# A change to a kernel

A Trainium2 kernel in raw Bass. Each change is traced through the code before it is run; then its result is given, and at the end why.

## The inputs

From the reference program:

~~~python
D_MODEL = 1024
BATCH = 1
SEQ = 2048
DEPTH = 1
DEC_BATCH = 8
DEC_SEQ = 8
PAST_LEN = 4096
PAGE_SIZE = 128
HEAD_DIM = 64
N_HEADS = D_MODEL // HEAD_DIM
SWA_HEADS = N_HEADS // 2
GDN_HEADS = N_HEADS - SWA_HEADS
SWA_KV_HEADS = 2
GQA_GROUP = SWA_HEADS // SWA_KV_HEADS
WINDOW = 128
ATTN_SCALE = HEAD_DIM ** -0.5
GDN_DK = HEAD_DIM
GDN_DV = HEAD_DIM
CONV_W = 4
GDN_CHUNK = 64
N_GROUPS = 8
EXPERTS_PER_GROUP = 8
N_EXPERTS = N_GROUPS * EXPERTS_PER_GROUP
TOP_K_IN_GROUP = 2
D_EXPERT = D_MODEL // 4
MOE_BLOCK = 128
EPS = 1e-6
SWA_Q = SWA_HEADS * HEAD_DIM
SWA_KV = SWA_KV_HEADS * HEAD_DIM
GDN_QK = GDN_HEADS * GDN_DK
GDN_V = GDN_HEADS * GDN_DV
GDN_CONV_CH = 2 * GDN_QK + GDN_V
D_MIX = SWA_Q + GDN_V
IN_SPLITS = (SWA_Q,
             SWA_Q + SWA_KV,
             SWA_Q + 2 * SWA_KV,
             SWA_Q + 2 * SWA_KV + GDN_CONV_CH,
             SWA_Q + 2 * SWA_KV + GDN_CONV_CH + GDN_V,
             SWA_Q + 2 * SWA_KV + GDN_CONV_CH + GDN_V + GDN_HEADS)
~~~

The reference program's inputs, by name, type and shape:

~~~text
x_prompt: float32 [1, 2048, 1024]
x_sample: float32 [8, 8, 1024]
cache_swa_k: float32 [1, 8, 128, 2, 64]
cache_swa_v: float32 [1, 8, 128, 2, 64]
state_gdn_conv: float32 [1, 8, 3, 1536]
state_gdn: float32 [1, 8, 8, 64, 64]
norm_mix: float32 [1, 1024]
w_in: float32 [1, 1024, 2832]
swa_sinks: float32 [1, 8]
gdn_conv_w: float32 [1, 4, 1536]
gdn_A_log: float32 [1, 8]
gdn_dt_bias: float32 [1, 8]
gdn_norm_w: float32 [1, 64]
w_out: float32 [1, 1024, 1024]
norm_ffn: float32 [1, 1024]
w_router_group: float32 [1, 1024, 8]
b_router_group: float32 [1, 8]
w_router_expert: float32 [1, 1024, 64]
b_router_expert: float32 [1, 8, 8]
w_exp_gate: float32 [1, 64, 1024, 256]
w_exp_up: float32 [1, 64, 1024, 256]
w_exp_down: float32 [1, 64, 256, 1024]
norm_final: float32 [1024]
~~~

## The kernel

This version passes the check below. Parts that the changes do not touch are left out, as marked.

~~~python
import math
from contextlib import ExitStack
import numpy as np
import concourse.bass as bass
from concourse import mybir
F32 = mybir.dt.float32
I32 = mybir.dt.int32
U32 = mybir.dt.uint32
ALU = mybir.AluOpType
ACT = mybir.ActivationFunctionType
AX = mybir.AxisListType.X
P = 128
D = 1024
SEQ = 2048
NT = SEQ // P
# ... lines 16 to 29 left out
KC = D // P
# ... lines 31 to 145 left out
def rows(ap, i, n=P):
    return ap[bass.ds(i * P, n), :]
# ... lines 148 to 151 left out
    def after(self, eng, t, k=None):
        if t >= 0:
            here = self.short if t == SAMPLES else self.n
            lost = self.n - self.short if t > SAMPLES else 0
            eng.wait_ge(self.sem, self.n * t - lost + (here if k is None else min(k, here)))
def project_in(nc, A, S, room_out):
# ... lines 158 to 181 left out
    with Phase(nc, "p1_") as ctx:
        sb, sem = ctx.sb, ctx.sem
        on = Once(ctx)
        two = range(2)
# ... lines 186 to 233 left out
        ps = ctx.psum([P, 8, 512])
# ... lines 235 to 272 left out
        def _(sp):
            def load_x(t):
                if t >= 4:
                    turned.after(sp, t - 4 if t < 6 else t - 2)
                sp.dma_start(x_at(t)[0:n_rows(t)], rows(xp, t) if t < NT else xs).then_inc(
# ... lines 278 to 312 left out
            def store_samples():
                sp.wait_ge(on["us_ready"], 5)
                for g in range(6):
                    r = slice(g % 2 * NS, g % 2 * NS + NS)
                    for lo, hi, name, to in PIECES:
                        a, b = max(lo, 512 * g), min(hi, 512 * (g + 1))
                        if a < b:
                            src = us[r, g // 2, a - 512 * g:b - 512 * g]
                            c = slice(to + a - lo, to + b - lo)
                            dst = conv_s[:, CW - 1:, c] if name == "conv" else rows(S[name], NT, NS)[:, c]
# ... lines 323 to 365 left out
            for s in range(ST):
                cols = slice(s * SN, (s + 1) * SN)
                for n in range(NJ + 1):
# ... lines 369 to 399 left out
                    if kind == "gate":
                        t = 4 * s + k
                        freed(sp, index(s, n))
                        sp.dma_start(rows(S["z"], t), zst[t % 2][:]).then_inc(z_out[t % 2], 16)
# ... lines 404 to 410 left out
                    if n > BACK_AT:
# ... lines 412 to 418 left out
                        sp.dma_start(rows(S["kv"], tile)[:, col], kvst[at % 3]).then_inc(kv_out[at % 3], 16)
# ... lines 420 to 473 left out
        def _(act):
# ... lines 475 to 483 left out
            def evacuate_x(t):
                at = t % 4 * P
                turned.after(act, t)
                nc.scalar.copy(xt[t // 4 % 2][:, 4:8, at:at + P], ps[:, 5, :].rearrange("p (c t) -> p c t", c=4)
                               ).then_inc(xt_act.sem, 1)
            def fill(s, i, c, job):
# ... lines 490 to 495 left out
                nc.scalar.copy(ext[q % 3][:, 0:CW - 1], tails[:, c, :]).then_inc(on["tail_taken"], 1)
                acc_done.after(act, job)
                nc.scalar.copy(ext[q % 3][:, CW - 1:], ps[:, job % 4, :]).then_inc(freed_act.sem, 1)
                act.wait_ge(on["tail_taken"], q + 1)
                freed(act, job)
                nc.scalar.copy(tails[:, c, :], ext[q % 3][:, SN:]).then_inc(tail_kept.sem, 1)
# ... lines 502 to 509 left out
            def values(t, job):
# ... lines 511 to 513 left out
                nc.scalar.copy(vst[b][:], ps[:, job % 4, 0:KVH * HD])
                nc.scalar.copy(ab[:, t, :], ps[:, job % 4, KVH * HD:KVH * HD + 2 * H]).then_inc(freed_act.sem, 1)
            def back(s, k):
# ... lines 517 to 523 left out
            def turned_sample(step):
                act.wait_ge(on["s_turns"], step + 1)
                eight = ps[:, 7, :].rearrange("p (c b t) -> p c b t", b=DB, t=DT)
                if step == 0:
                    squared.after(act, NT)
                    turned.after(act, NT)
                    nc.scalar.copy(s_ext[:, 0:3, :, CW - 1:], eight[:, 0:3])
                    nc.scalar.copy(s_ext[:, 7:11, :, CW - 1:], eight[:, 3:7])
                    nc.scalar.copy(s_ak, ps[:, 7, 7 * NS:]).then_inc(on["s_turned"], 1)
                elif step == 1:
                    nc.scalar.copy(s_ext[:, 3:7, :, CW - 1:], eight[:, 0:4])
                    nc.scalar.copy(s_aq.rearrange("p (b m t) -> p m b t", b=DB, m=4), eight[:, 4:8]).then_inc(on["s_turned"], 1)
                else:
                    old = ps[:, 7, NS:NS + 6 * 48].rearrange("p (c b t u) -> p c b t u", c=6, b=DB, u=2)
                    for u in two:
                        nc.scalar.copy(s_ext[:, 6 * u:6 * u + 6, :, 0:CW - 1], old[:, :, :, :, u])
                    nc.scalar.copy(s_ext[:, 11, :, CW - 1:], eight[:, 0]).then_inc(on["s_turned"], 1)
# ... lines 541 to 546 left out
            def sample_sums():
                act.wait_ge(on["s_sums"], 1)
                nc.scalar.copy(s_root, ps[0:NS, 7, 0:2 * H]).then_inc(on["s_sums_kept"], 1)
            def sample_back():
                act.wait_ge(on["s_backs"], 1)
                nc.scalar.copy(s_kv[0:NS], ps[0:NS, 7, :]).then_inc(on["s_back_kept"], 1)
# ... lines 553 to 557 left out
            for s in range(ST):
                for n in range(NJ + 1):
# ... lines 560 to 576 left out
                    if s == ST - 1 and n in SAMPLE_AT and SAMPLE_AT[n] < 2:
# ... lines 578 to 581 left out
                        if g == 0:
                            nc.scalar.copy(us[0:NS, 0, :].rearrange("p (m a d) -> p a m d", m=4, a=2),
                                           ps[0:NS, 7, :].rearrange("p (a m d) -> p a m d", m=4, a=2)
                                           ).then_inc(on["us_ready"], 1)
                            nc.scalar.copy(us[NS:P, 0, :], ps[NS:P, 7, :]).then_inc(on["us_ready"], 1)
                        else:
                            nc.scalar.copy(us[:, 1, :], ps[:, 7, :]).then_inc(on["us_ready"], 1)
                    if kind == "conv":
                        fill(s, n, k, job)
                    if s == 0 and n == 1:
                        act.wait_ge(on["cache_turns"], 2)
                        nc.scalar.copy(y[:, 3, :], ps[:, 7, :]).then_inc(on["cache_turned"], 1)
# ... lines 594 to 597 left out
                    if n == KEEP_AT:
                        sums_done.after(act, 2 * s + 1)
                        act.wait_ge(on["sums_out"], 64 * s)
                        nc.scalar.copy(sums[:], ps[:, 6, :]).then_inc(sums_kept.sem, 1)
                    if kind == "values":
                        values(4 * s + k, job)
                    if BACK_AT < n <= BACK_AT + 4:
                        back(s, n - BACK_AT - 1)
# ... lines 606 to 614 left out
        def _(dve):
# ... lines 616 to 656 left out
            def back(s, k):
# ... lines 658 to 716 left out
            for s in range(ST):
                for n in range(NJ + 1):
# ... lines 719 to 765 left out
                    if n > BACK_AT + 4:
                        back(s, n - BACK_AT - 1)
        @block.tensor
        def _(pe):
# ... lines 770 to 804 left out
            def back(s, k):
# ... lines 806 to 887 left out
            for s in range(ST):
                xt_vec.after(pe, 4 * s + 3)
                xt_act.after(pe, 4 * s + 3)
                for n in range(NJ + 1):
# ... lines 892 to 906 left out
                    if n > BACK_AT:
                        back(s, n - BACK_AT - 1)
# ... lines 909 to 933 left out
class Signal:
    def __init__(self, sem, n, ahead=1):
        self.sem, self.n, self.ahead = sem, n, ahead
    def back(self, i, d):
        return self.n * (i + (1 + self.ahead - d))
    def before(self, i):
        return self.back(i, 1)
    def part(self, i, k):
        return self.back(i, 1) + k
    def all(self, i):
        return self.back(i, 0)
# ... lines 945 to 1035 left out
def mix_prompt(nc, A, S, O, K):
    GH, KV = H * HD, KVH * HD
    NL = len(STEPS)
    NQ, SI = NT + 1, SAMPLES
    with Phase(nc, "p3_") as ctx:
        sb, sem = ctx.sb, ctx.sem
        on = Once(ctx)
        two = range(2)
# ... lines 1044 to 1053 left out
        upto, after, ones = (sb(n, [P, P]) for n in ("upto", "after", "ones"))
# ... lines 1055 to 1083 left out
        mixt = [sb(f"mixt{b}", [P, KC, P]) for b in two]
# ... lines 1085 to 1087 left out
        hnt = sb("hnt", [P, KC, P])
        lg = K["lg"]
        place_i = sb("place_i", [P, 5, 2], I32)
        s_upto, s_after, own_seq = (sb(n, [P, k]) for n, k in (("s_upto", P), ("s_after", P), ("own_seq", DB)))
        s_keys, sink_rows = sb("s_keys", [P, 4, W + NS]), sb("sink_rows", [P, 1])
        kct, vc = sb("kct", [P, DB, W]), sb("vc", [P, DB, KV])
        s_state = sb("s_state", [P, H // 2, DB, HD])
        es, s_gt, g_own = sb("es", [P, 2 * H]), sb("s_gt", [P, H // 2, DB]), sb("g_own", [NS, DB, H])
        s_flat, pt_flat = s[:].rearrange("p h k -> p (h k)"), pt[:].rearrange("p v c j t -> p (v c j t)")
        s_s = s_flat[:, 0:4 * (W + NS)].rearrange("p (n k) -> p n k", n=4)
        s_pt, s_ptn = pt_flat[:, 0:512], pt_flat[0:NS, 512:1024]
        split2 = sb("split2", [NS, 2 * DB * HD])
        s_split = [f.rearrange("p (a b d) -> p a b d", a=2, b=DB) for f in (
            pt_flat[0:NS, 1024:], s_flat[0:NS, 1024:], split2[:], pt_flat[0:NS, 1024:])]
        e_all = oo[:].rearrange("p h d -> p (h d)")[:, 0:NT * H].rearrange("p (t h) -> p t h", t=NT)
        kct_flat, vc_flat = kct[:].rearrange("p b j -> p (b j)"), vc[:].rearrange("p b c -> p (b c)")
        keys_flat = s_keys[:].rearrange("p n k -> p (n k)")
        rank = keys_flat[:, 0:6 * NE].rearrange("p (t e) -> p t e", t=6)
        bias, route = keys_flat[:, 6 * NE:6 * NE + NR], keys_flat[:, 6 * NE + NR:6 * NE + NR + ROUTE_MIX]
        choices = [Choice(hi - lo, vc_flat[:, 0:360], vc_flat[:, 360:365], vc_flat[:, 365:410], vc_flat[:, 410:425],
                          vc_flat[:, 425:585], vc_flat[:, 585:745], kct_flat[:, 0:640], kct_flat[:, 640:1024], bias, route)
                   for lo, hi in GROUPS[0:3]]
        place_f = [vc_flat[:, 745:745 + 2 * c.n].rearrange("p (t k) -> p t k", k=2) for c in choices]
        halves = vc_flat[:, 755:1024]
        GROUP_AT, EXPERTS_AT, PLACE_AT = {8: 0, 11: 1, 14: 2}, {9: 0, 12: 1, 15: 2}, {10: 0, 13: 1, 16: 2}
# ... lines 1113 to 1120 stand in the diff
            "kq", "kv", "aq", "ak", "av", "z"))
        x_in = count("x_in", 16)
        kd_ready, r8_ready, hr_ready = (count(n) for n in ("kd_ready", "r8_ready", "hr_ready"))
        dec_ready, th_ready, vn1_ready, vn_ready, osq_ready = (count(n) for n in (
            "dec_ready", "th_ready", "vn1_ready", "vn_ready", "osq_ready"))
        far_ready, invt_ready = count("far_ready", 1, 0), count("invt_ready")
        p_ready, pn_ready = count("p_ready"), count("pn_ready", 2)
        pt_act, pt_vec, state_own = count("pt_act", 2, 1), count("pt_vec", 2, 1), count("state_own", 1, 0)
        mixt_act, hsq_ready, hnt_act, lg_ready = (count(n) for n in ("mixt_act", "hsq_ready", "hnt_act", "lg_ready"))
        r_ready, r2_ready, qs_read, o_ready, state_ready, oss_ready, mix_ready = (count(n) for n in (
            "r_ready", "r2_ready", "qs_read", "o_ready", "state_ready", "oss_ready", "mix_ready"))
        lt_ready, qk_read, qkt_ready, zs_ready = (count(n) for n in ("lt_ready", "qk_read", "qkt_ready", "zs_ready"))
        yc_ready, inv_ready, turned_ready = count("yc_ready", NL, 2), count("inv_ready", NL + 1, 3), count(
            "turned_ready", NL + 1, 3)
        masked, nmax_ready, den_ready, swa_mixed = count("masked", 2), count("nmax_ready"), count("den_ready"), count("swa_mixed")
        h_ready, hn_ready, hnt_vec = count("h_ready", 2), count("hn_ready"), count("hnt_vec")
        scored, dsum_done, kkqk_done, qs_done = count("scored", 2), count("dsum_done"), count("kkqk_done"), count("qs_done")
        limited = count("limited", 1, 0)
        yc_done, x_done = count("yc_done", NL + 2, 3), count("x_done", NL + 1, 2)
        v1_done, lv_done, v_done, kdv_done, o_done = (count(n) for n in ("v1_done", "lv_done", "v_done", "kdv_done", "o_done"))
        pt_turned, pv_done, mixt_turned, proj_done = count("pt_turned", 4, 2), count("pv_done"), count("mixt_turned"), count(
            "proj_done", 2)
        hnt_turned, lg_done = count("hnt_turned", 2), count("lg_done")
        h_out, hn_out = count("h_out", 16), count("hn_out", 16)
        w_window, w_delta = A["w_out"][0][0:GH], A["w_out"][0][GH:]
# ... lines 1146 to 1167 left out
        for name, cache, at in (("k", A["cache_swa_k"], GH), ("v", A["cache_swa_v"], GH + KV)):
            new = O[name + "_sample"][0].rearrange("b j h d -> b j (h d)")
            last = S["kp"] if name == "k" else S["av"][SEQ:SEQ + W, :]
            COPIES += [(O[name + "_prompt"][0, 0].rearrange("j h d -> j (h d)"), last),
                       (new[:, 0:W - DT], cache[0].rearrange("b j h d -> b j (h d)")[:, DT:]),
                       (new[:, W - DT:], rows(S["qkv"], NT, NS).rearrange("(b t) c -> b t c", b=DB)[:, :, at:at + KV])]
# ... lines 1174 to 1190 left out
        def _(sp):
# ... lines 1192 to 1200 left out
            def load_values(t):
# ... lines 1202 to 1205 left out
                load(kv[b][0:r].rearrange("p u h d -> p (u h d)"), rows(S["kv"], data(t), r), kv_in[b])
            def load_window(t):
# ... lines 1208 to 1210 left out
                if t == SI:
# ... lines 1212 to 1214 left out
                    load(av[b][0:NS, 0, :], rows(S["qkv"], NT, NS)[:, GH + KV:], av_in[b])
# ... lines 1216 to 1221 left out
                load(zs[b][0:r].rearrange("p h d -> p (h d)"), rows(S["z"], d, r), z_in[b])
            def load_x(t):
# ... lines 1224 to 1226 left out
                else:
                    load(x, rows(A["x_prompt"][0], data(t)), x_in.sem)
# ... lines 1229 to 1233 left out
                load(dst, src, on["third_in"])
            load_keys(1)
            load_values(1)
            load_window(1)
            load_x(0)
            sp.wait_ge(on["gate_done"], 4)
            for dst, src in WEIGHTS:
                load(dst, src, on["weights_in"])
            for dst, src in SMALL_S:
                load(dst, src, on["samples_in"])
            for dst, src in COPIES:
                sp.dma_start(dst, src).then_inc(on["copied"], 16)
            for t in range(2, NQ):
                load_keys(t)
                load_values(t)
                if t == SI + 3:
                    state_ready.after(sp, SI)
                    for a in two:
                        for m in range(H // 2):
                            sp.dma_start(O["gdn_sample"][0, :, 2 * m + a].rearrange("b k v -> k b v"),
                                         s_state[a * HD:(a + 1) * HD, m]).then_inc(on["stored_samples"], 16)
                    masked.after(sp, SI)
                    load(bias[:, 0:NG], A["b_router_group"].to_broadcast([P, NG]), on["route_in"])
                    load(bias[:, NG:].rearrange("p (g e) -> p g e", g=NG), A["b_router_expert"].to_broadcast([P, NG, EPG]),
                         on["route_in"])
                    load(route, A["c_route"][:, 0:ROUTE_MIX], on["route_in"])
                if t == NT - 3:
                    sp.wait_ge(on["gate_out"], 64)
                load_window(t)
                if t > 2:
                    load_x(t - 2)
            load_x(NQ - 2)
            load_x(NQ - 1)
            state_ready.after(sp, NQ - 1)
            for par in two:
                sp.dma_start(O["gdn_prompt"][0, 0].rearrange("(m a) k v -> a k m v", a=2)[par],
                             state[par * HD:(par + 1) * HD]).then_inc(on["stored_state"], 16)
            sp.wait_ge(on["stored_state"], 32)
            sp.wait_ge(on["stored_samples"], 16 * H)
            sp.wait_ge(on["copied"], 16 * len(COPIES))
            sp.wait_ge(K["ids_out"], 16 * 2 * GROUPS[3][0])
            for sig in (h_out, hn_out):
                sig.after(sp, NQ - 1)
        @block.gpsimd
        def _(pool):
            nc.gpsimd.memset(state[:], 0.0).then_inc(on["cleared"], 1)
            for b in two:
                nc.gpsimd.memset(invt[b][:], 0.0).then_inc(on["invt_cleared"], 1)
            pool.wait_ge(on["first_in"], FIRST_IN)
            pool.wait_ge(on["gates_in"], 16)
            def spread_gates():
                pool.wait_ge(on["samples_in"], SAMPLES_IN)
                nc.gpsimd.tensor_tensor(gt[:], bc(gates[:, NT, 0:H], [P, H, P], 2), bc(s_upto[:], [P, H, P], 1), ALU.mult
                                        ).then_inc(on["gt_ready"], 1)
            def key_decay(t):
                b = t % 2
# ... lines 1290 to 1397 left out
        def _(act):
            def four(bank):
                return ps[:, bank, :].rearrange("p (h t) -> p h t", h=4)
            def pair_decays(t):
                if t == SI:
                    qk_read.after(act, t - 1)
                    lt_ready.after(act, t - 1)
# ... lines 1405 to 1412 left out
            def far_copy(t):
# ... lines 1414 to 1417 left out
                nc.scalar.copy(yc[:].rearrange("p h e -> p (h e)"), ps[:, 0, 0:H * BL]).then_inc(far_ready.sem, 1)
            def spread_inverse(t):
# ... lines 1420 to 1422 left out
                for q in two:
                    even, odd = block_of(2 * q), block_of(2 * q + 1)
                    nc.scalar.copy(invt[b][even, :, 0:BL], turned[even])
                    nc.scalar.copy(invt[b][odd, :, BL:], turned[odd])
# ... lines 1427 to 1458 left out
                        ins.then_inc(pn_ready.sem, 1)
            def first_values(t):
                v1_done.after(act, t)
                o_done.after(act, t - 1)
                nc.scalar.copy(vn[0:HD], ps[0:HD, 4, :].rearrange("p (h d) -> p h d", h=H)).then_inc(vn1_ready.sem, 1)
            def new_values(t):
                v_done.after(act, t)
                nc.scalar.copy(vn[HD:P], ps[HD:P, 4, :].rearrange("p (h d) -> p h d", h=H)).then_inc(vn_ready.sem, 1)
            def output_squares(t):
                o_ready.after(act, t)
                oss_ready.after(act, t - 1)
                nc.scalar.activation(oo[:], o[:], ACT.Square).then_inc(osq_ready.sem, 1)
            def gate_tanh(t):
                b = t % 2
                act.wait_ge(z_in[b], use(t))
                zs_ready.after(act, t - 1)
                nc.scalar.activation(th[:], zs[b][:], ACT.Tanh, scale=0.5).then_inc(th_ready.sem, 1)
            def turned_probabilities(t, n):
                if t == SI:
                    if n == 0:
                        pt_turned.after(act, t, 1)
                        pv_done.after(act, t - 1)
                        nc.scalar.copy(s_pt, ps[:, 7, :]).then_inc(pt_act.sem, 1)
                    return
# ... lines 1483 to 1489 stand in the diff
                nc.scalar.copy(pt[:, v, :, 2 * a:2 * a + 2, :].rearrange("p c j t -> p c (j t)"),
# ... lines 1491 to 1503 stand in the diff
                r = n_rows(t)
                act.dma_start(rows(S["h"], data(t), r), h[t % 2][0:r]).then_inc(h_out.sem, 16)
                hr_ready.after(act, t - 1)
                hn_out.after(act, t - 1)
                hnt_turned.after(act, t - 1)
                nc.scalar.activation(hn[:].rearrange("p c q -> p (c q)"), h[t % 2][:], ACT.Square, accum_out=hss[:]).then_inc(hsq_ready.sem, 1)
            def turned_hn(t):
                hn_ready.after(act, t)
                r = n_rows(t)
                act.dma_start(rows(S["hn"], data(t), r), hn[0:r].rearrange("p c q -> p (c q)")).then_inc(hn_out.sem, 16)
                hnt_turned.after(act, t)
                lg_done.after(act, t - 1)
                nc.scalar.copy(hnt[:, 4:8, :], four(3)).then_inc(hnt_act.sem, 1)
            def logits(t):
                lg_done.after(act, t)
                if t >= GROUPS[2][0]:
                    act.wait_ge(on["shifted"], 1 if t < GROUPS[2][1] else 2)
                if t == SI - 3:
                    nc.scalar.activation(es[:], ps[:, 2, P:P + 2 * H], ACT.Exp)
                    for a in two:
                        hp = slice(a * HD, (a + 1) * HD)
                        ins = nc.scalar.activation(s_gt[hp], ps[hp, 2, 2 * P:2 * P + DB * H].rearrange(
                            "p (b m a) -> p a m b", b=DB, a=2)[:, a], ACT.Exp)
                    ins.then_inc(on["s_exps"], 1)
                nc.scalar.copy(lg_of(t), ps[:, 2, 0:NR]).then_inc(lg_ready.sem, 1)
            def counts(g):
# ... lines 1530 to 1533 left out
                nc.scalar.copy(keys_flat[:, 0:size], ps[:, 3, 0:size]).then_inc(on["counted"], 1)
            def exponents(g):
                act.wait_ge(on["shifted"], g + 1)
                nc.scalar.activation(choices[g].ex, choices[g].ex, ACT.Exp).then_inc(on["exps"], 1)
            def sample_products():
                act.wait_ge(on["s_products"], 1)
                oss_ready.after(act, SI - 1)
                for a in two:
                    hp = slice(a * HD, (a + 1) * HD)
                    ins = nc.scalar.copy(s_prod[hp].rearrange("p c m t -> p (c m t)"), ps[hp, 4 + a, :])
                ins.then_inc(on["s_prod_ready"], 1)
            for dst, src in FIRST:
                act.dma_start(dst[:], src).then_inc(on["first_in"], 16)
            for dst, src in SECOND:
                act.dma_start(dst[:], src).then_inc(on["second_in"], 16)
            act.wait_ge(on["gates_done"], 1)
            flat = "p t h -> p (t h)"
            nc.scalar.activation(e_up[:].rearrange(flat), ps[:, 0, 0:NT * H], ACT.Exp).then_inc(on["e_ready"], 1)
            act.wait_ge(on["left_ready"], 1)
            nc.scalar.activation(e_left[:], e_left[:], ACT.Exp).then_inc(on["e_ready"], 1)
            nc.scalar.activation(e_all[:].rearrange(flat), ps[:, 5, 0:NT * H], ACT.Exp).then_inc(on["e_all_ready"], 1)
            act.wait_ge(on["e_all_ready"], 1)
            e_tot = e_all[:].rearrange("p t (m a) -> p a t m", a=2)
            nc.scalar.copy(gtot[0:HD], e_tot[0:HD, 0])
            nc.scalar.copy(gtot[HD:P], e_tot[HD:P, 1]).then_inc(on["e_ready"], 1)
            last_gates(0)
            pair_decays(0)
            last_gates(1)
# ... lines 1562 to 1575 stand in the diff
                    layer_square(t - 2)
                if t == SI:
                    sample_products()
                if back:
                    turned_mix(t - 1)
                gate_tanh(t)
                first_values(t)
                if t in PLACE_AT:
# ... lines 1584 to 1593 stand in the diff
                turned_probabilities(t, 2)
                if front:
                    spread_inverse(t + 1)
                    far_copy(t + 1)
                    spread_corner(t + 1)
                if t + 2 < NQ:
                    pair_decays(t + 2)
                if t in GROUP_AT:
                    exponents(GROUP_AT[t])
            turned_mix(NQ - 1)
            layer_square(NQ - 2)
            turned_hn(NQ - 2)
            layer_square(NQ - 1)
            logits(NQ - 2)
            turned_hn(NQ - 1)
            logits(NQ - 1)
        @block.vector
        def _(dve):
            tt, stt = nc.vector.tensor_tensor, nc.vector.scalar_tensor_tensor
            def odd_even(t):
                return t.rearrange("p (m a) d -> p a m d", a=2)
            kkqk = ps[:, 0:4, :].rearrange("p a b -> p (a b)").rearrange("p (a m c t) -> p a m c t", a=2, m=4, c=2)
            def lower(t):
                b = t % 2
                kkqk_done.after(dve, t)
# ... lines 1619 to 1623 left out
                ins.then_inc(lt_ready.sem, 1)
# ... lines 1625 to 1630 left out
            def query_keys(t):
                b = t % 2
                o_done.after(dve, t - 2)
                tt(odd_even(qkt[b][:]), kkqk[:, :, :, 1, :], odd_even(dec[:]), ALU.mult).then_inc(qk_read.sem, 1)
            def causal(t):
                b = t % 2
                qk_read.after(dve, t)
# ... lines 1638 to 1732 left out
            def mask(t, g):
# ... lines 1734 to 1738 left out
                if t == SI:
                    if g == 0:
                        dve.wait_ge(on["samples_in"], SAMPLES_IN)
                    stt(s_s[:, 2 * g:2 * g + 2, :], ps[:, 6 + g, 0:2 * (W + NS)].rearrange("p (n k) -> p n k", n=2), ATT,
                        s_keys[:, 2 * g:2 * g + 2, :], ALU.mult, ALU.add).then_inc(masked.sem, 1)
                    return
                stt(s[:, 4 * g:4 * g + 4, :], banks.rearrange("p a (j k) -> p (a j) k", j=2), ATT,
                    bc((band if t else band0)[:], [P, 4, 2 * W], 1), ALU.mult, ALU.add).then_inc(masked.sem, 1)
            def maxima(t):
                masked.after(dve, t)
# ... lines 1749 to 1756 left out
                    dve.wait_ge(on["max_own"], 3 * t + 3)
                    nc.vector.tensor_scalar(sm8[:, 0:4], nm8[:, 0:4], sink_rows[:], None, ALU.add).then_inc(nmax_ready.sem, 1)
                    return
                nc.vector.tensor_reduce(m8[:], s[:], AX, ALU.max).then_inc(on["max_own"], 1)
                dve.wait_ge(on["max_own"], 3 * t + 1)
                tt(m8[:], m8[:], sinks[:], ALU.max).then_inc(on["max_own"], 1)
                dve.wait_ge(on["max_own"], 3 * t + 2)
                nc.vector.tensor_scalar_mul(nm8[:], m8[:], -1.0).then_inc(on["max_own"], 1)
                den_ready.after(dve, t - 1)
                tt(sm8[:], sinks[:], m8[:], ALU.subtract).then_inc(nmax_ready.sem, 1)
            def denominators(t):
                p_ready.after(dve, t)
                pn_ready.after(dve, t - 1)
                some = slice(0, 4 if t == SI else H)
                tt(den8[:, some], sum8[:, some], sm8[:, some], ALU.add).then_inc(on["den_own"], 1)
                dve.wait_ge(on["den_own"], t + 1)
                nc.vector.reciprocal(den8[:, some], den8[:, some]).then_inc(den_ready.sem, 1)
            def turned_probabilities(t, n):
                if t == SI:
                    if n == 1:
                        pt_turned.after(dve, t, 2)
                        pv_done.after(dve, t - 1)
                        nc.vector.tensor_copy(s_ptn, ps[0:NS, 4, :]).then_inc(pt_vec.sem, 1)
                    return
# ... lines 1781 to 1793 stand in the diff
                        ins = nc.vector.tensor_copy(mixt[t % 2][:, 2 * a:2 * a + 2, 0:NS].rearrange("p j (b t) -> p j b t", b=DB),
                                                    heads[:, a])
                    ins.then_inc(swa_mixed.sem, 1)
                    return
                nc.vector.tensor_copy(mixt[t % 2][:, 0:4, :], ps[:, 7, :].rearrange("p (m t) -> p m t", m=4)
                                      ).then_inc(swa_mixed.sem, 1)
            def layer_sum(t, n):
                cols = slice(512 * n, 512 * (n + 1))
                x_in.after(dve, t)
                h_out.after(dve, t - 2)
                hsq_ready.after(dve, t - 2)
                hn_ready.after(dve, t - 2)
                proj_done.after(dve, t, n + 1)
                tt(h[t % 2][:, cols], ps[:, 7 - n, :], x[:, cols], ALU.add).then_inc(h_ready.sem, 1)
            def layer_norm(t):
                hr_ready.after(dve, t)
                hn_out.after(dve, t - 1)
                hnt_turned.after(dve, t - 1)
                hsq_ready.after(dve, t)
                stt(hn[:].rearrange("p c q -> p (c q)"), h[t % 2][:], hr[:], gain[:], ALU.mult, ALU.mult).then_inc(hn_ready.sem, 1)
            def turned_hn(t):
                hnt_turned.after(dve, t, 1)
                lg_done.after(dve, t - 1)
                nc.vector.tensor_copy(hnt[:, 0:4, :], ps[:, 2, :].rearrange("p (c t) -> p c t", c=4)
                                      ).then_inc(hnt_vec.sem, 1)
# ... lines 1819 to 1824 left out
            def shift_logits(g):
                lo, hi = GROUPS[g]
                if g == 0:
                    pv_done.after(dve, SI)
                    masked.after(dve, SI)
# ... lines 1830 to 1869 left out
            for t in range(NQ):
                front, back, far = t + 1 < NQ, t > 0, t > 1
# ... lines 1872 to 1895 left out
                if back:
# ... lines 1897 to 1953 left out
        def _(pe):
            mm, tr = nc.tensor.matmul, nc.tensor.transpose
            def pair_sums(t):
                qk_read.after(pe, t - 1)
                lt_ready.after(pe, t - 1)
# ... lines 1959 to 1982 left out
            def diagonal_blocks(t):
                qk_read.after(pe, t)
                lt_ready.after(pe, t)
# ... lines 1986 to 2065 left out
            def new_values(t, part):
                b = t % 2
                top, low = slice(0, HD), slice(HD, P)
                if part == 0:
                    invt_ready.after(pe, t)
                    r_ready.after(pe, t)
                    masked.after(pe, t)
# ... lines 2073 to 2079 left out
                        ins = mm(ps[top, 4, cols], invt[b][top, k, :], r[top, k, :], start=True, stop=True)
                    elif part == 1:
                        ins = mm(ps[low, 4, cols], lt[b][top, k, low], vn[top, k, :], start=True, stop=True)
                    else:
                        ins = mm(ps[low, 4, cols], invt[b][low, k, :], r[low, k, :], start=True, stop=True)
                ins.then_inc((v1_done, lv_done, v_done)[part].sem, 1)
            def state_and_output(t):
                b = t % 2
                kd_ready.after(pe, t)
                vn_ready.after(pe, t)
                for k in range(0 if t == SI else H):
                    ins = mm(ps[half_of(k), 5, (k // 2) * HD:(k // 2 + 1) * HD], kd[b][:, k, :], vn[:, k, :],
                             start=True, stop=True)
                if t == SI:
                    sample_kdv(0)
                else:
                    ins.then_inc(kdv_done.sem, 1)
                qkt_ready.after(pe, t)
                for k in range(H):
                    ins = mm(ps[:, 4, k * HD:(k + 1) * HD], qkt[b][:, k, :], vn[:, k, :], start=True, stop=True)
                ins.then_inc(o_done.sem, 1)
            def scores(t, g):
                b = t % 2
                if g == 0:
                    pe.wait_ge(aq_in[b], use(t))
# ... lines 2105 to 2110 stand in the diff
                    flat = aq[b][:].rearrange("p m t -> p (m t)")
                    for d in range(4 * g, 4 * g + 4):
                        for v in two:
                            row, at = 64 * (d % 2) + 32 * v, d // 2 % 2 * (W + NS)
                            mm(ps[row:row + 32, 6 + g, at:at + W], flat[half_of(v), 32 * d:32 * d + 32], kct[half_of(v), d, :],
                               start=True, stop=True)
                            ins = mm(ps[row:row + 32, 6 + g, at + W:at + W + NS], flat[half_of(v), 32 * d:32 * d + 32],
                                     ak[b][half_of(v), 0, 0:NS], start=True, stop=True)
                    ins.then_inc(scored.sem, 1)
                    return
                for j in two:
                    for a in two:
                        ins = mm(ps[:, (4 if g else 6) + a, j * 256:(j + 1) * 256], aq[b][half_of(a), 2 * g + j, :],
                                 ak[b][half_of(a), 0 if g == a else 1, :], start=True, stop=True)
                ins.then_inc(scored.sem, 1)
            def turn_probabilities(t, n):
                if t == SI:
                    if n == 0:
                        pn_ready.after(pe, t)
                        h_ready.after(pe, t - 1, 1)
                    elif n == 1:
                        o_ready.after(pe, t)
                    else:
                        return
                    for k in range(4):
# ... lines 2136 to 2167 left out
                                     s_pt[:, 64 * d + 32 * v:64 * d + 32 * v + 32], start=False, stop=(d == DB - 1))
                    ins.then_inc(pv_done.sem, 1)
                    return
                for c in two:
                    for v in two:
                        ins = mm(ps[half_of(v), 7, :], av[b][:, c, half_of(v)], pt[:, v, c].rearrange("p m t -> p (m t)"),
                                 start=(c == 0), stop=(c == 1))
                ins.then_inc(pv_done.sem, 1)
            def turn_mix(t):
                mix_ready.after(pe, t)
                if t < NQ - 1:
                    masked.after(pe, t + 1, 2 if t + 1 == SI else 1)
                for c in range(4):
                    ins = tr(ps[:, 6, c * P:(c + 1) * P], mix[:, c * P:(c + 1) * P], ident[:])
                ins.then_inc(mixt_turned.sem, 1)
            def project(t, piece):
                n, first = piece // 4, 2 * (piece % 4)
                if piece == 0:
                    swa_mixed.after(pe, t)
                elif piece == 2:
                    mixt_act.after(pe, t)
                for c in (first, first + 1):
                    ins = mm(ps[:, 7 - n, :], mixt[t % 2][:, c, :], w_out[:, c, n * 512:(n + 1) * 512],
                             start=(c == 0), stop=(c == KC - 1))
                if piece % 4 == 3:
# ... lines 2193 to 2198 stand in the diff
                if p % 4 == 3:
                    ins.then_inc(on["gate_done"], 1)
            def turn_hn(t):
                hn_ready.after(pe, t)
                qk_read.after(pe, min(t + 3, NQ - 1))
                lt_ready.after(pe, min(t + 3, NQ - 1))
                lg_ready.after(pe, t - 1)
                if t + 2 in PLACE_AT:
                    pe.wait_ge(on["counted"], PLACE_AT[t + 2] + 1)
                for a in two:
                    for c in range(4):
                        ins = tr(ps[:, 2 + a, c * P:(c + 1) * P], hn[:, 4 * a + c, :], ident[:])
                    ins.then_inc(hnt_turned.sem, 1)
            def logits(t):
                hnt_vec.after(pe, t)
                hnt_act.after(pe, t)
                for c in range(KC):
                    ins = mm(ps[:, 2, 0:NR], hnt[:, c, :], w_route[:, c, :], start=(c == 0), stop=(c == KC - 1))
                if t == SI - 3:
                    pe.wait_ge(on["g_own_ready"], 1)
                    mm(ps[:, 2, P:P + H], s_upto[:], gates[:, NT, 0:H], start=True, stop=True)
                    mm(ps[:, 2, P + H:P + 2 * H], s_after[:], gates[:, NT, 0:H], start=True, stop=False)
                    mm(ps[:, 2, P + H:P + 2 * H], ident[:], gates[:, NT, 2 * H:], start=False, stop=True)
                    ins = mm(ps[:, 2, 2 * P:2 * P + DB * H], ones[0:NS, :], g_own[:].rearrange("p b h -> p (b h)"),
                             start=True, stop=True)
                ins.then_inc(lg_done.sem, 1)
            def counts(t):
                pe.wait_ge(on["both_ready"], PLACE_AT[t] + 1)
                qk_read.after(pe, min(t + 1, NQ - 1))
                lt_ready.after(pe, min(t + 1, NQ - 1))
                earlier(mm, ps[:, 3, :], choices[PLACE_AT[t]], upto, ones).then_inc(on["counts_done"], 1)
            for p in range(3):
                gate_piece(p)
            pe.wait_ge(on["first_in"], FIRST_IN)
            pe.wait_ge(on["gates_in"], 16)
            for bank, m in ((0, upto), (1, after), (5, ones), (6, upto)):
                ins = mm(ps[:, bank, 0:NT * H].rearrange("p (t h) -> p t h", t=NT), m[:], gates[:, 0:NT, 0:H],
                         start=True, stop=True)
            ins.then_inc(on["gates_done"], 1)
            pe.wait_ge(on["g_cols_ready"], 1)
            mm(ps[:, 4, 0:P], g_cols[:].rearrange("p n t k -> p (n t k)"), upto[:], start=True, stop=True
               ).then_inc(on["g_rows_done"], 1)
            gate_piece(3)
            pe.wait_ge(on["g_rows_ready"], 1)
            pair_sums(0)
            pe.wait_ge(on["g_sum_ready"], 2)
            gate_piece(4)
            pe.wait_ge(on["e_ready"], 3)
            key_products(0)
            gate_piece(5)
# ... lines 2249 to 2264 stand in the diff
                state_products(t)
                scores(t, 0)
                if front:
                    key_products(t + 1)
                scores(t, 1)
                if t == SI:
                    turn_products()
                if back:
                    turn_mix(t - 1)
                if t == 1:
                    pe.wait_ge(on["weights_in"], WEIGHTS_IN)
                    pe.wait_ge(on["weights_scaled"], 1)
# ... lines 2277 to 2285 stand in the diff
                    diagonal_blocks(t + 1)
# ... lines 2287 to 2297 stand in the diff
                if front:
# ... lines 2299 to 2304 stand in the diff
                    sample_kdv(1)
                turn_probabilities(t, 0)
                turn_probabilities(t, 1)
                if front:
                    level_products(t + 1, 2)
                if far:
                    logits(t - 2)
                if front:
                    level_update(t + 1, 2)
                if t == SI:
                    sample_kdv(2)
                if back:
                    project(t - 1, 5)
                if front:
                    level_products(t + 1, 3)
                turn_probabilities(t, 2)
                turn_probabilities(t, 3)
                if front:
                    level_update(t + 1, 3)
                if t == SI:
                    sample_kdv(3)
                if back:
                    project(t - 1, 6)
                window_output(t)
                if front:
# ... lines 2330 to 2334 left out
                if back:
# ... lines 2336 to 2353 left out
def moe(nc, A, S, O, K):
# ... lines 2355 to 2362 left out
    with Phase(nc, "p5_") as ctx:
        sb, sem = ctx.sb, ctx.sem
        on = Once(ctx)
# ... lines 2366 to 2371 left out
        two = range(2)
# ... lines 2373 to 2434 left out
        ps = ctx.psum([P, 8, 512])
# ... lines 2436 to 2455 left out
        def _(sp):
# ... lines 2457 to 2467 left out
            def load_weights(j, e, b):
                sp.wait_ge(gu_done.sem, gu_done.back(j, R))
# ... lines 2470 to 2472 left out
                sp.wait_ge(down_done.sem, down_done.back(j, R))
# ... lines 2474 to 2491 left out
            with sp.Fori(NE - R, total, R) as i:
                for b in ring:
                    e = sp.value_load(owner[0:1, bass.ds(2 * (i + (b + R - NE)), 1)], min_val=0, max_val=NE - 1)
                    q = sp.value_load(owner[0:1, bass.ds(2 * (i + (b + 2 * R - NE)) + 1, 1)], min_val=0, max_val=NE * PLACES)
                    sp.wait_ge(homes_own.sem, homes_own.back(i + (b + R - NE), R))
# ... lines 2497 to 2517 left out
            def store(t):
                sp.wait_ge(on["out_ready"], t + 1)
                sp.dma_start(rows(yp, t) if t < NT else ys, out[t % OB][0:n_rows(t)]).then_inc(stored[t % OB], 16)
# ... lines 2521 to 2528 left out
        def _(pool):
            def gather(j, b):
                pool.wait_ge(xt_ready.sem, xt_ready.back(j, R))
# ... lines 2532 to 2542 left out
            def gather_listed(j, b, arrived):
                ts, tt = nc.gpsimd.tensor_scalar, nc.gpsimd.tensor_tensor
                pool.wait_ge(xt_ready.sem, xt_ready.back(j, R))
# ... lines 2546 to 2631 left out
        def _(act):
            act.wait_ge(on["shifted"], 1)
            nc.scalar.activation(last.ex, last.ex, ACT.Exp).then_inc(on["exps"], 1)
            def gate(j, b):
                act.wait_ge(gu_done.sem, gu_done.all(j))
                act.wait_ge(mid_ready.sem, mid_ready.back(j, 2))
                nc.scalar.activation(th[b], ps[:, 2 + b, 0:DE], ACT.Tanh, scale=0.5).then_inc(th_ready.sem, 1)
            def evacuate_y(j, b, sent):
                act.wait_ge(down_done.sem, down_done.all(j))
                act.wait_ge(y_out[b], sent)
                nc.scalar.copy(y[b][:, 512:], ps[:, 1 if b else 6, :]).then_inc(y_act.sem, 1)
# ... lines 2643 to 2683 left out
        def _(dve):
# ... lines 2685 to 2753 left out
            def turn_x(j, b, bx, x_count):
                dve.wait_ge(x_in[bx], x_count)
                dve.wait_ge(gu_done.sem, gu_done.back(j, 2))
                nc.vector.transpose(xt[b].rearrange("p c (g r) -> p g c r", g=4), x[bx].rearrange("p (g a c) -> p g c a", g=4, c=KC)
                                    ).then_inc(xt_ready.sem, 1)
            def gate(j, b):
                dve.wait_ge(th_ready.sem, th_ready.all(j))
                dve.wait_ge(midt_ready.sem, midt_ready.back(j, 2))
# ... lines 2762 to 2770 left out
            def turn_mid(j, b):
                dve.wait_ge(mid_ready.sem, mid_ready.all(j))
                dve.wait_ge(down_done.sem, down_done.back(j, 2))
# ... lines 2774 to 2819 left out
        def _(pe):
# ... lines 2821 to 2837 left out
            def gate_up(j, b, bw, arrived):
                pe.wait_ge(xt_ready.sem, xt_ready.all(j))
                pe.wait_ge(mid_ready.sem, mid_ready.back(j, 2))
# ... lines 2841 to 2845 left out
            def down(j, b, bw, arrived):
                pe.wait_ge(midt_ready.sem, midt_ready.all(j))
                pe.wait_ge(down_in[bw], arrived)
                for n in two:
                    pe.wait_ge(y_act.sem if n else y_vec.sem, y_vec.back(j, 2))
# ... lines 2851 to 2905 left out
    S = scratch(nc)
# ... lines 2907 to 2942 left out
~~~

## The check

Each version is built for the chip and then run in the instruction-level simulator with its race detector on. The run must end, and the outputs must be finite and agree with the reference within bounds. A version can fail by a data race, a semaphore race, a deadlock, NaN or inf, wrong values, a read of memory that it has not written, or a refusal by the build. The simulator fills memory that was never written with NaN and refuses most reads of bytes that still belong to an earlier tile.

## Change 1, to the kernel above

~~~diff
--- before.py
+++ after.py
@@ -1113,8 +1113,9 @@
         SEND_AT = {10: (0, 0, 5), 11: (0, 5, 10), 13: (1, 0, 5), 14: (1, 5, 10), 16: (2, 0, 6)}
         def lg_of(t):
             return lg[:, t % 10, :]
-        GATE_BANK = [7, 6, 5, 4]
-        z_last = pt_flat.rearrange("p (j n) -> p j n", j=4)
+        GATE_BANK = [7, 6, 6, 3]
+        z_last = [pt_flat[:, 0:512], pt_flat[:, 512:1024]] + [mixt[1][:, 4 * j:4 * j + 4, :].rearrange("p c n -> p (c n)")
+                                                              for j in two]
         s_prod = oo[:].rearrange("p h d -> p (h d)").rearrange("p (c m t) -> p c m t", c=2, m=4)
         ps = ctx.psum([P, 8, 512], "ps")
         kq_in, kv_in, aq_in, ak_in, av_in, z_in = ([sem(f"{n}{b}_in") for b in two] for n in (
@@ -1483,7 +1484,7 @@
                 pt_turned.after(act, t, n + 1)
                 pv_done.after(act, t - 1)
                 if t == 0:
-                    act.wait_ge(on["gate_out"], 64)
+                    act.wait_ge(on["gate_out"], 32)
                 if t == SI + 1:
                     kdv_done.after(act, SI)
                 v, a = n // 2, n % 2
@@ -1491,13 +1492,15 @@
                                ps[:, PT_BANK[n], :].rearrange("p (c u) -> p c u", c=2)).then_inc(pt_act.sem, 1)
             def last_gates(j):
                 act.wait_ge(on["gate_done"], j + 1)
-                nc.scalar.copy(z_last[:, j, :], ps[:, GATE_BANK[j], :]).then_inc(on["gate_kept"], 1)
+                nc.scalar.copy(z_last[j], ps[:, GATE_BANK[j], :]).then_inc(on["gate_kept"], 1)
             def store_gates(j):
                 act.wait_ge(on["gate_kept"], j + 1)
-                act.dma_start(rows(S["z"], NT - 4 + j), z_last[:, j, :]).then_inc(on["gate_out"], 16)
+                act.dma_start(rows(S["z"], NT - 4 + j), z_last[j]).then_inc(on["gate_out"], 16)
             def turned_mix(t):
                 mixt_turned.after(act, t)
                 proj_done.after(act, t - 2)
+                if t == 1:
+                    act.wait_ge(on["gate_out"], 64)
                 nc.scalar.copy(mixt[t % 2][:, 4:8, :], four(6)).then_inc(mixt_act.sem, 1)
             def layer_square(t):
                 h_ready.after(act, t)
@@ -1562,14 +1565,10 @@
             pair_decays(1)
             for j in two:
                 store_gates(j)
-            last_gates(2)
             act.wait_ge(on["invt_cleared"], 2)
             spread_inverse(0)
-            last_gates(3)
             far_copy(0)
             spread_corner(0)
-            for j in (2, 3):
-                store_gates(j)
             for t in range(NQ):
                 front, back, far = t + 1 < NQ, t > 0, t > 1
                 if far:
@@ -1584,10 +1583,17 @@
                     counts(PLACE_AT[t])
                 probabilities(t)
                 new_values(t)
+                if t == 0:
+                    last_gates(2)
                 if far:
                     turned_hn(t - 2)
                 normalize(t)
+                if t == 0:
+                    last_gates(3)
                 output_squares(t)
+                if t == 0:
+                    for j in (2, 3):
+                        store_gates(j)
                 turned_probabilities(t, 0)
                 if far:
                     logits(t - 2)
@@ -1781,13 +1787,15 @@
                 pt_turned.after(dve, t, n + 1)
                 pv_done.after(dve, t - 1)
                 if t == 0:
-                    dve.wait_ge(on["gate_out"], 64)
+                    dve.wait_ge(on["gate_out"], 32)
                 v, a = n // 2, n % 2
                 nc.vector.tensor_copy(pt[:, v, :, 2 * a:2 * a + 2, :].rearrange("p c j t -> p c (j t)"),
                                       ps[:, PT_BANK[n], :].rearrange("p (c u) -> p c u", c=2)).then_inc(pt_vec.sem, 1)
             def window_output(t):
                 pv_done.after(dve, t)
                 proj_done.after(dve, t - 2)
+                if t == 1:
+                    dve.wait_ge(on["gate_out"], 64)
                 if t == SI:
                     heads = ps[:, 7, 0:4 * NS].rearrange("p (b j a t) -> p a j b t", b=DB, j=2, a=2)
                     for a in two:
@@ -2105,6 +2113,8 @@
                     pe.wait_ge(ak_in[b], use(t))
                     h_ready.after(pe, t - 2)
                     swa_mixed.after(pe, t - 1)
+                    if t == 1:
+                        pe.wait_ge(on["gate_kept"], 4)
                 elif t != SI:
                     qs_read.after(pe, t)
                 if t == SI:
@@ -2193,6 +2203,11 @@
                     ins.then_inc(proj_done.sem, 1)
             def gate_piece(p):
                 j, first = p // 4, 2 * (p % 4)
+                if p == 8:
+                    masked.after(pe, 0)
+                if p == 12:
+                    qk_read.after(pe, 1)
+                    lt_ready.after(pe, 1)
                 for c in (first, first + 1):
                     ins = mm(ps[:, GATE_BANK[j], :], x_last[:, c, j * P:(j + 1) * P], w_gate[:, c, :],
                              start=(c == 0), stop=(c == KC - 1))
@@ -2249,16 +2264,14 @@
             pe.wait_ge(on["second_in"], SECOND_IN)
             diagonal_blocks(0)
             pair_sums(1)
-            gate_piece(6)
             for n in range(NL):
                 level_products(0, n)
-                gate_piece(7 + 2 * n)
+                if n in (0, 2):
+                    gate_piece(6 + n // 2)
                 level_update(0, n)
-                gate_piece(8 + 2 * n)
             far_products(0)
-            gate_piece(15)
             far_update(0)
-            pe.wait_ge(on["gate_kept"], 4)
+            pe.wait_ge(on["gate_kept"], 2)
             pe.wait_ge(on["cleared"], 1)
             for t in range(NQ):
                 front, back, far = t + 1 < NQ, t > 0, t > 1
@@ -2277,9 +2290,14 @@
                 if back:
                     project(t - 1, 0)
                     project(t - 1, 1)
+                else:
+                    gate_piece(8)
+                    gate_piece(9)
                 new_values(t, 0)
                 if back:
                     project(t - 1, 2)
+                else:
+                    gate_piece(10)
                 if t in PLACE_AT:
                     counts(t)
                 if front:
@@ -2287,11 +2305,17 @@
                 new_values(t, 1)
                 if back:
                     project(t - 1, 3)
+                else:
+                    gate_piece(11)
                 if front:
                     level_products(t + 1, 0)
+                if not back:
+                    gate_piece(12)
                 new_values(t, 2)
                 if far:
                     turn_hn(t - 2)
+                if not back:
+                    gate_piece(13)
                 if front:
                     level_update(t + 1, 0)
                 state_and_output(t)
@@ -2299,6 +2323,9 @@
                     level_products(t + 1, 1)
                 if back:
                     project(t - 1, 4)
+                else:
+                    gate_piece(14)
+                    gate_piece(15)
                 if front:
                     level_update(t + 1, 1)
                 if t == SI:
~~~

### Trace

1. Hunks in order.
- H1: `GATE_BANK` goes from [7, 6, 5, 4] to [7, 6, 6, 3]. `z_last` becomes two 512-column slices of `pt_flat` plus `mixt[1][:, 0:4]` and `mixt[1][:, 4:8]`.
- H2, H6: the ACT and DVE `turned_probabilities` at t = 0 wait for `gate_out` 32 instead of 64.
- H3: `last_gates` and `store_gates` use `z_last[j]`; `turned_mix(1)` waits for `gate_out` 64.
- H4, H5: `last_gates(2)`, `last_gates(3)`, `store_gates(2)` and `store_gates(3)` move from the ACT prologue into trip t = 0.
- - H6 also: DVE `window_output(1)` waits for `gate_out` 64.
- - H7: PE `scores(1, 0)` waits for `gate_kept` 4.
- - H8: `gate_piece(8)` waits for `masked` of tile 0; `gate_piece(12)` waits for `qk_read` and `lt_ready` of tile 1.
- - H9: the PE prologue keeps pieces 0 to 7 and ends on `gate_kept` 2.
- - H10 to H12: pieces 8 to 15 go into trip t = 0.

2. Shapes and piece counts. `mixt[1][:, 4j:4j+4, :]` is [128, 4, 128], contiguous, 512 columns, which matches one bank. Before the change the prologue ran pieces `7 + 2n`, `8 + 2n` and then 15, which gives NL = 4. Now n = 0 gives piece 6 and n = 2 gives piece 7. Pieces 0 to 5 are unchanged and 8 to 15 follow in trip 0. All sixteen run once, in order, so `gate_done` counts 1 to 4 for j = 0 to 3. No allocation is added.

3. The `gate_out` semaphore. Four DMAs on the ACT queue each add 16. The new waits are for 32, by ACT and DVE at t = 0, and they must mean that stores 0 and 1, which read `pt_flat[:, 0:1024]`, have landed.
- ACT order in trip 0: `output_squares(0)`, `store_gates(2)`, `store_gates(3)`, then `turned_probabilities(0, 0)` with `act.wait_ge(on["gate_out"], 32)`.
- So all four DMAs are issued before ACT reaches its wait for 32.
- Is there a wait on `gate_out` between stores 0, 1 and stores 2, 3? `store_gates` has only `act.wait_ge(on["gate_kept"], j + 1)`. The printed `last_gates`, `new_values`, `output_squares`, `first_values` and `gate_tanh` hold none.
- The other printed waits on `gate_out` are 64 in `turned_mix(1)`, 64 in `window_output(1)`, 64 on SP at t = 13, and the DVE 32. None of them precedes stores 2 and 3.
- Does the DVE wait for 32 come before store 2 through another chain? DVE `turned_probabilities(0, 1)` first does `pt_turned.after(dve, 0, 2)`. It then increments `pt_vec`, which no printed ACT line waits on ahead of the stores. ACT's stores need only `gate_kept` and `o_ready(0)`, and PE `state_and_output(0)` comes before `turn_probabilities(0, 0)`. The chain does not exist.
- The Trainium skill, "DMA: Bandwidth & Descriptors", states that HWDGE completion is not in issue order. It also warns that with DMAs in flight on one semaphore, a later DMA's increments can fill the count for an earlier one.
- The value 32 can therefore be met by stores 0 and 1, or by any mix that includes stores 2 and 3. The old value 64 was the total of all four and had only one meaning.
- Finding: a wait that different increments can meet. Behind it lies a write-after-read on `pt` against stores 0 and 1.

4. Bank 6 for j = 2, writers and readers before it.
- j = 1 in bank 6 is copied by `last_gates(1)`; PE's `pe.wait_ge(on["gate_kept"], 2)` precedes the loop.
- `scores(0, 0)` writes banks 6 and 7, since `(4 if g else 6) + a`. DVE `mask` reads them, and `masked.after(pe, 0)` at p = 8 covers both halves.
- `turn_mix` is skipped at t = 0. Pieces 8 to 11 accumulate with `start=(c == 0)`, and between them `new_values` writes bank 4.
- The banks of `diagonal_blocks` and `level_products` are in lines left out.

5. Bank 6 after j = 2. The next printed writer is `scores(1, 0)`, which now waits for `gate_kept` 4. `turn_mix(0)` and `project(0, 4..7)` come later on PE. `PT_BANK` is left out; the printed sample branches use banks 7 and 4. On the printed lines bank 6 is held until `last_gates(2)` has read it.

6. Bank 3 for j = 3.
- `key_products(1)` feeds `kkqk` over banks 0 to 3, read by DVE `lower(1)` and `query_keys(1)`. Piece 12 waits on `qk_read` and `lt_ready` of tile 1.
- - Among the users whose banks are printed, the next is `key_products(2)` in trip 1, issued after `scores(1, 0)` and so behind `gate_kept` 4.
- `turn_hn(0)` at t = 2 and `counts` at t = 10 come later still.
- The banks of `pair_sums`, `level_update` and `far_products` are not printed.

7. Deadlock around the moved waits.
- ACT `last_gates(2)` needs piece 11. PE reaches it after `new_values(0, 1)`, which precedes `new_values(0, 2)`; ACT has just waited for that through `v_done`. It is already met.
- ACT `last_gates(3)` needs piece 15, after `state_and_output(0)`. That needs `vn_ready(0)`, incremented by ACT `new_values(0)` earlier in the same trip.
- Piece 12 needs `qk_read(1)` and `lt_ready(1)`. The printed head of `diagonal_blocks` waits on the same two signals, and `diagonal_blocks(1)` is issued earlier in trip 0. No new edge arises.
- SP: `sp.wait_ge(on["gate_done"], 4)` now passes only inside trip 0 and holds back `WEIGHTS`, `SMALL_S`, `COPIES` and the loads for t ≥ 2. The loads for tiles 0 and 1 are issued before it. PE waits for `weights_in` at t == 1. The call sites of `spread_gates` and the value of SI are left out.
- No printed cycle closes.

8. `mixt[1]` as staging. ACT writes it in `last_gates(2)` and `last_gates(3)`, and stores 2 and 3 read it after `gate_kept` 3 and 4. Its regular writers are `window_output(1)` for chunks 0:4 and `turned_mix(1)` for chunks 4:8. Both now wait for 64, the full total, which only all four completions can reach. `project(1, ...)` reads after `swa_mixed` and `mixt_act`.

9. Removed waits and operands. The PE wait drops from 4 to 2. Banks 4 and 5 no longer hold gates, and bank 7 is covered by `gate_kept` 2. `invt_cleared` stays. `x_last` and `w_gate` are now read during trip 0; their definitions are left out, and the SP wait on `gate_done` 4 still precedes the `WEIGHTS` loads. The `S["z"]` rows 12 to 15 are read after `sp.wait_ge(on["gate_out"], 64)` at t = 13. The new copies are fp32 ACT reads of PSUM into SBUF, and the DMAs read SBUF, both legal.

10. Weighing. The bank 6 handovers and the `mixt[1]` staging close on printed waits, and no printed cycle exists. The open fault is step 3: stores 2 and 3 increment `gate_out` with no order against the waits for 32, on every schedule, since ACT issues them before its own wait. This is met in trip 0 of `mix_prompt`. The overwrite of `pt` while stores 0 and 1 read it follows only after that wait and ranks second. The forecast is a semaphore race on `gate_out`.

Verdict before the run: it fails with a semaphore race (chance of passing: 13 in 100).

### Result

The version failed with a semaphore race.

~~~text
SemaphoreRace: Activation (I-4794) waits for semaphore $173 p3_gate_out >= 32, which can be met by Activation (I-4742) (incremented it to 16), Activation (I-4744) (incremented it to 32) and also by Activation (I-4789) (incremented it to 48), Activation (I-4791) (incremented it to 64): on hardware the wait may pass after either.
~~~

## Trying a fix

Step 3 found it: `p3_gate_out >= 32` at I-4794 is met by stores 0 and 1 (I-4742, I-4744) or by stores 2 and 3 (I-4789, I-4791). Waiting for 32 before stores 2 and 3 orders them after the counted increments, for the DVE wait too.

~~~diff
--- before.py
+++ after.py
@@ -1593,4 +1593,5 @@
                 output_squares(t)
                 if t == 0:
+                    act.wait_ge(on["gate_out"], 32)
                     for j in (2, 3):
                         store_gates(j)
~~~

Only stores 0 and 1 can now bring the count to 32, so both waits for 32 have one meaning, and 64 remains the full total. Those stores are issued in the prologue and need nothing from trip 0, so no cycle arises. The remaining risk is a hidden second fault: left-out bank users, or buffers sharing space with `x_last` or `w_gate`, now read during trip 0. Chance of passing: 72 in 100.

The patched version passed the check.

The pass confirms that holding stores 2 and 3 behind stores 0 and 1 removes the race; the patched version was not run on a chip. The patch cures the fault and keeps every hunk. It gives up letting the two pairs of stores be in flight together, and it leaves the t = 0 wait for 32 in ACT's `turned_probabilities` redundant. The pass shows no second fault in the left-out banks or buffers.

## Why change 1 failed

The rule comes from the message and agrees with the Trainium skill, "DMA: Bandwidth & Descriptors": a partial count on a semaphore shared by DMAs in flight can be filled by the later ones, since completion is not in issue order. Before the change both t = 0 waits asked for 64, the sum 4 × 16, which needs all four stores. A chip is exposed too: the copy into `pt` could start while store 0 or 1 still reads it (not run).

The trace in hindsight. Step 3 decided it. One detail of step 7 is false: not all loads for tile 1 precede the SP wait on `gate_done` 4, since `load_x(1)` is issued in the SP loop at t = 3, by `if t > 2: load_x(t - 2)`, behind that wait. The forecast does not rest on it.

Steps 4 to 7 and 9 rested partly on left-out lines: `PT_BANK`, the banks of `diagonal_blocks`, `level_products`, `pair_sums`, `level_update` and `far_products`, the call site of `spread_gates`, the value of SI, and where `x_last` and `w_gate` live. The patched version touches none of these and passes, so in the simulator the handovers of banks 6 and 3 and the later SP wait on `gate_done` 4 raise no race or deadlock.

The DVE wait for 32 is not named in the message, but it was likely ambiguous in the same way. In the patched version the later increments are ordered after those that it counts, which makes it safe without a line of its own.

To carry over. When a wait asks for less than the full total of its semaphore, list every increment that the wait does not count. The count names the intended transfers if each of those increments is ordered after the wait or after the increments that it counts.
